# A change to a kernel

A Trainium2 kernel in Tile. Each change is traced through the code before it is run; then its result is given, and at the end why.

## The inputs

From the reference program:

~~~python
D_MODEL = 1024
BATCH = 1
SEQ = 512
DEPTH = 2
N_A = DEPTH // 2
N_B = DEPTH - N_A
DIFF_HEADS = 8
DIFF_HEAD_DIM = 64
DIFF_V_DIM = 2 * DIFF_HEAD_DIM
DIFF_QK_WIDTH = DIFF_HEADS * 2 * DIFF_HEAD_DIM
DIFF_V_WIDTH = DIFF_HEADS * DIFF_V_DIM
MLA_HEADS = 8
MLA_NOPE = 128
MLA_ROPE = 64
MLA_V = 128
Q_LORA = 384
KV_LORA = 256
D_FF = 4 * D_MODEL
ROPE_THETA = 10000.0
EPS = 1e-6
SUBLN_EPS = 1e-5
Q_BLOCK = 128
kernel_name = "yoco_diffattn_mla_hybrid"
_drawn_inputs = setup_inputs
def setup_inputs(seed: int = 0) -> dict:
    key = jax.random.key(seed)
    ks = jax.random.split(key, 24)
    return {
        "x": jax.random.normal(ks[0], (BATCH, SEQ, D_MODEL), jnp.float32),
        "attn_norm_g": _g(ks[1], (DEPTH, D_MODEL)),
        "w_qkv_a": _w(ks[2], (N_A, D_MODEL, 2 * DIFF_QK_WIDTH + DIFF_V_WIDTH), D_MODEL),
        "lambda_q1": 0.1 * jax.random.normal(ks[3], (N_A, DIFF_HEAD_DIM), jnp.float32),
        "lambda_k1": 0.1 * jax.random.normal(ks[4], (N_A, DIFF_HEAD_DIM), jnp.float32),
        "lambda_q2": 0.1 * jax.random.normal(ks[5], (N_A, DIFF_HEAD_DIM), jnp.float32),
        "lambda_k2": 0.1 * jax.random.normal(ks[6], (N_A, DIFF_HEAD_DIM), jnp.float32),
        "subln_g": _g(ks[7], (N_A, DIFF_V_DIM)),
        "w_o_a": _w(ks[8], (N_A, DIFF_V_WIDTH, D_MODEL), DIFF_V_WIDTH),
        "kv_in_norm_g": _g(ks[9], (D_MODEL,)),
        "w_dkv": _w(ks[10], (D_MODEL, KV_LORA + MLA_ROPE), D_MODEL),
        "kv_norm_g": _g(ks[11], (KV_LORA,)),
        "w_ukv": _w(ks[12], (KV_LORA, MLA_HEADS * (MLA_NOPE + MLA_V)), KV_LORA),
        "w_dq": _w(ks[13], (N_B, D_MODEL, Q_LORA), D_MODEL),
        "q_norm_g": _g(ks[14], (N_B, Q_LORA)),
        "w_uq": _w(ks[15], (N_B, Q_LORA, MLA_HEADS * (MLA_NOPE + MLA_ROPE)), Q_LORA),
        "w_o_b": _w(ks[16], (N_B, MLA_HEADS * MLA_V, D_MODEL), MLA_HEADS * MLA_V),
        "mlp_norm_g": _g(ks[17], (DEPTH, D_MODEL)),
        "w_up": _w(ks[18], (DEPTH, D_MODEL, D_FF), D_MODEL),
        "w_down": _w(ks[19], (DEPTH, D_FF, D_MODEL), D_FF),
        "final_norm_g": _g(ks[20], (D_MODEL,)),
    }
def setup_inputs(seed=0):
    import zlib
    import numpy as np
    out = dict(_drawn_inputs(seed))
    spreads = {}
    factors = {'lambda_q1': 2.863,
     'lambda_q2': 8.0,
     'subln_g': 3.788,
     'kv_in_norm_g': 8.0,
     'kv_norm_g': 8.0,
     'q_norm_g': 8.0,
     'mlp_norm_g': 2.678,
     'final_norm_g': 2.941}
    for name, (base, spread) in spreads.items():
        noise = np.random.default_rng([zlib.crc32(name.encode()), seed]).standard_normal(out[name].shape)
        drawn = base * np.exp(spread * noise) if base else spread * noise
        out[name] = __import__('jax').numpy.asarray(drawn.astype(out[name].dtype))
    for name, factor in factors.items():
        out[name] = (out[name] * factor).astype(out[name].dtype)
    return out
~~~

## The kernel

This version passes the check below.

~~~python
import math
from contextlib import ExitStack
import numpy as np
import concourse.bass as bass
import concourse.tile as tile
from concourse import mybir
from concourse._compat import with_exitstack
F32 = mybir.dt.float32
F32R = mybir.dt.float32r
AF = mybir.ActivationFunctionType
ALU = mybir.AluOpType
P = 128
T = 512
NT = T // P
D = 1024
KD = D // P
DFF = 4096
NH = 8
HD = 64
EPS = 1e-6
SUBLN_EPS = 1e-5
LAMBDA_INIT = 0.8 - 0.6 * math.exp(-0.3 * 0)
SCALE_A = HD ** -0.5
SCALE_B = (128 + 64) ** -0.5
MASKED = -1e30
KEY_RESTS = 3
G_ATTN_A, G_ATTN_B, G_MLP_A, G_MLP_B, G_KVIN, G_KV, G_Q, G_SUB = 0, 8, 16, 24, 32, 40, 42, 45
G_ROWS = 46
class Engines:
    class Ordered:
        def __init__(self, owner, engine):
            self.owner, self.engine = owner, engine
        def __getattr__(self, name):
            op = getattr(self.engine, name)
            if name == "dma_start" or not self.owner.kept:
                return op
            def call(*args, **kw):
                return self.owner.tc.keep_in_program_order(op(*args, **kw))
            return call
    def __init__(self, tc):
        self.tc, self.kept = tc, False
        self.sync = tc.nc.sync
        self.vector, self.scalar, self.tensor, self.gpsimd = (
            self.Ordered(self, e) for e in (tc.nc.vector, tc.nc.scalar, tc.nc.tensor, tc.nc.gpsimd))
class Weights:
    RAW, DEPTH = 4, 3
    def __init__(self, nc, pool, size):
        self.nc, self.pool, self.size = nc, pool, size
        self.specs, self.raws, self.parts = [], [], []
        self.taken = self.split = 0
        self.eng = nc.vector
    def add(self, name, shape, loads, beside=False, outs=None, eng=None):
        self.specs.append((name, shape, loads, beside, outs, eng or self.eng))
        return len(self.specs) - 1
    def tile(self, dt, name, tag, shape, bufs):
        n = shape[1] * shape[2]
        assert n <= self.size, (name, shape)
        t = self.pool.tile([P, self.size], dt, name=name, tag=tag, bufs=bufs)
        return t[:, :n].rearrange("p (a b) -> p a b", b=shape[2])
    def load(self, upto):
        while len(self.raws) < min(upto, len(self.specs)):
            name, shape, loads, *_ = self.specs[len(self.raws)]
            raw = self.tile(F32, name + "r", "raw", shape, self.RAW)
            for to, src in loads:
                self.nc.sync.dma_start(raw[to], src)
            self.raws.append(raw)
    def prep_h(self, upto):
        while len(self.parts) < min(upto, len(self.specs)):
            n = len(self.parts)
            self.load(n + 1)
            name, shape, _, beside, outs, eng = self.specs[n]
            h = self.tile(F32R, name + "h", "wh", (P, shape[1], shape[2] * (2 if beside else 1)), self.DEPTH)
            l = h if beside else self.tile(F32R, name + "l", "wl", shape, self.DEPTH)
            for d, v in outs or [(lambda t: t[:, :, :shape[2]], lambda t: t)]:
                self.nc.scalar.copy(d(h), v(self.raws[n]))
            self.parts.append((h, l))
    def prep(self, upto):
        self.prep_h(upto)
        while self.split < min(upto, len(self.specs)):
            n = self.split
            name, shape, _, beside, outs, eng = self.specs[n]
            h, l = self.parts[n]
            to = l[:, :, shape[2]:] if beside else l
            for d, v in outs or [(lambda t: t[:, :, :shape[2]], lambda t: t)]:
                eng.tensor_sub(d(to), v(self.raws[n]), d(h).bitcast(F32))
            self.raws[n] = None
            self.split += 1
            self.load(n + 1 + self.RAW)
    def get(self, n):
        assert n == self.taken, (n, self.taken, self.specs[n][0])
        self.taken += 1
        self.prep(n + 1)
        got, self.parts[n] = self.parts[n], None
        return got
    def ahead(self):
        self.prep(self.taken + 1)
class Filler:
    def __init__(self, jobs):
        self.gen = self.chain(jobs)
        self.left = sum(c for c, _ in jobs)
        self.debt = 0.0
    @staticmethod
    def chain(jobs):
        for _, job in jobs:
            yield from job()
    def pull(self, us):
        self.debt += us
        while self.debt > 0:
            c = next(self.gen, None)
            if c is None:
                self.left = self.debt = 0.0
                return
            self.debt -= c
            self.left -= c
    def drain(self):
        self.pull(1e9)
class Later:
    def __init__(self):
        self.now, self.count, self.due = 0.0, 0, []
    def add(self, us, fn):
        self.count += 1
        self.due.append((self.now + us, self.count, fn))
        self.due.sort(key=lambda d: d[:2])
    def spent(self, us):
        self.now += us
        while self.due and self.due[0][0] <= self.now:
            self.due.pop(0)[2]()
    def flush(self):
        while self.due:
            self.due.pop(0)[2]()
class Weave:
    def __init__(self, later):
        self.active, self.later, self.fill = [], later, None
    def tick(self, share, fill):
        n = max(1, len(self.active))
        for t in list(self.active):
            if next(t, StopIteration) is StopIteration:
                self.active.remove(t)
            else:
                fill.pull(share / n)
        if not self.active:
            fill.pull(share)
    def run(self, tasks, per, fill, marks):
        total, n = fill.left, 0
        self.fill = fill
        while n < len(tasks) * per or self.active:
            if n % per == 0 and n < len(tasks) * per:
                self.active.insert(0, tasks[n // per])
            (n0, us0), (n1, us1) = next(((p, q) for p, q in zip(marks, marks[1:]) if n < q[0]), (marks[-1],) * 2)
            target = us1 if n1 == n0 else us0 + (us1 - us0) * (n + 1 - n0) / (n1 - n0)
            self.tick(max(0.0, target - (total - fill.left)), fill)
            n += 1
        fill.drain()
    def need(self, there):
        while not there():
            if self.fill.left > 0:
                self.fill.pull(3 * PASS * 512)
            else:
                self.later.flush()
def side(jobs, task, every):
    fill = Filler(jobs)
    while next(task, StopIteration) is not StopIteration:
        fill.pull(every)
    fill.drain()
ALL = slice(None)
UNIT = 1152
PASS = 0.000422
POOL, DVE = (lambda nc: nc.gpsimd), (lambda nc: nc.vector)
SPACE = 0.5
OUT_US = (2.3, 2.6)
ROPE_US = (7, 9.0)
AT_TABLES = 3.5
AT_B = (6.5, 10.0)
AT_U = (19.0, 22.0)
AT_C = (29.0, 30.5)
ROPE_E = (POOL, POOL)
W_E = POOL
FIRST_E = (DVE, DVE, DVE, POOL, DVE, POOL)
FIRST_BE = (DVE, DVE, DVE, POOL)
LAT_E = (DVE, DVE)
KV_TAGS = ("tr", "s")
V0_TAGS = ("o", "s")
QR_TAG = "tr"
OP_TAGS = ("acc", "s", "acc", "s", "acc")
FIRST_A, FIRST_B = 8.0, 6.0
LAG_A = (2, 1, 2, 2)
LAG_B = (1, 1, 2, 2)
LAG_N = (2, 2, 4, 1)
MARKS_A = ((0, 8.0), (56, 104.0), (76, 128.0))
MARKS_B = ((0, 3.0), (24, 22.5), (36, 36.2), (48, 38.0), (70, 54.0))
ORDER_A = (1, 2, 4, 3, 9, 5, 10, 6, 11, 7)
@with_exitstack
def trunk(ctx: ExitStack, tc: tile.TileContext, io: dict, out: bass.AP):
    nc = Engines(tc)
    PSUM = bass.MemoryType.PSUM
    const = ctx.enter_context(tc.tile_pool(name="const", bufs=1))
    wp = ctx.enter_context(tc.tile_pool(name="wp", bufs=1))
    ap = ctx.enter_context(tc.tile_pool(name="ap", bufs=1))
    ps = ctx.enter_context(tc.tile_pool(name="ps", bufs=1, space=PSUM))
    NBIG = 43
    BANKS = {"acc": 3, "s": 2, "tr": 2, "o": 1}
    def big(name, dt=F32):
        return ap.tile([P, T], dt, name=name, tag="big", bufs=NBIG)
    def small(name, n=8):
        return ap.tile([P, n], F32, name=name, tag="small", bufs=48)
    def bank(name, tag):
        return ps.tile([P, T], F32, name=name, tag=tag, bufs=BANKS[tag])
    def xs_set(name):
        t = [[ap.tile([P, 4, T], F32R, name=f"{name}{n}{m}", tag="xs", bufs=4) for m in "hl"] for n in range(2)]
        return t, [tuple(t[c // 4][m][:, c % 4, :] for m in range(2)) for c in range(KD)]
    W = Weights(nc, wp, UNIT)
    later = Later()
    weave = Weave(later)
    def w_view(w, c0, n, k0, nk):
        return w.rearrange("(k p) m -> p k m", p=P)[:, k0:k0 + nk, c0:c0 + n]
    def w_unit(w, c0, n, k0, nk, name, **kw):
        return W.add(name, (P, nk, n), [((ALL,), w_view(w, c0, n, k0, nk))], **kw)
    turned = [(lambda t: t.rearrange("p k (m j z) -> p (k m) j z", z=2, j=HD // 2),
               lambda t: t.rearrange("p k (m z j) -> p (k m) j z", z=2, j=HD // 2))]
    def w_units(w, c0, n, name, k0=0, nk=KD, step=4, **kw):
        return [(w_unit(w, c0, n, k, min(step, k0 + nk - k), f"{name}_{k}", **kw), k - k0, min(step, k0 + nk - k))
                for k in range(k0, k0 + nk, step)]
    def rsqrt_cols(dst, ms, eps, scale=None):
        n = ms.shape[1]
        e = small("rs_e", n)
        if scale is None:
            nc.vector.tensor_scalar_add(e, ms, eps)
        else:
            nc.vector.tensor_scalar(e, ms, scale, eps, op0=ALU.mult, op1=ALU.add)
        nc.gpsimd.tensor_tensor(dst, e, mhalf.to_broadcast([P, n]), op=ALU.pow)
    def transposes(dst, src_of, n=NT):
        for i in range(n):
            nc.tensor.transpose(dst[:, i * P:(i + 1) * P], src_of(i), ident)
    def row_wide(cols, name):
        wide = big(name + "_w")
        nc.vector.tensor_copy(wide.rearrange("p (i q) -> p i q", q=P),
                              cols.unsqueeze(2).to_broadcast([P, NT, P]))
        return wide
    def row_ps(wide, name):
        dst = bank(name + "_ps", "tr")
        transposes(dst, lambda i: wide[:, i * P:(i + 1) * P])
        return dst
    def split_into(h, l, src, scale=None):
        if scale is None:
            nc.scalar.copy(h, src)
            nc.vector.tensor_sub(l, src, h.bitcast(F32))
        else:
            nc.scalar.activation(h, src, AF.Copy, scale=scale)
            nc.vector.scalar_tensor_tensor(l, src, scale, h.bitcast(F32), op0=ALU.mult, op1=ALU.subtract)
    def split(src, name, scale=None):
        h, l = big(name + "h", F32R), big(name + "l", F32R)
        split_into(h, l, src, scale)
        return h, l
    def mm3(dst, a, b, start, stop):
        (ah, al), (bh, bl) = a, b
        nc.tensor.matmul(dst, ah, bh, start=start, stop=False)
        nc.tensor.matmul(dst, ah, bl, start=False, stop=False)
        nc.tensor.matmul(dst, al, bh, start=False, stop=stop)
        us = 3 * PASS * max(256, dst.shape[-1])
        later.spent(us)
        return us
    def sub(pair, *idx):
        return tuple(t[idx] for t in pair)
    def square_sum(src, accum, first, eng=POOL):
        if first:
            nc.scalar.activation(accum, src, AF.Square)
        else:
            sq = big("sq")
            nc.scalar.activation(sq, src, AF.Square)
            eng(nc).tensor_add(accum, accum, sq)
    def col_sums(src, dst, name):
        d = bank(name + "ps", "tr")
        for i in range(NT):
            nc.tensor.matmul(d[:, 2 * i:2 * i + 2], src[:, i * P:(i + 1) * P], ones[:, 0:2].bitcast(F32),
                             start=True, stop=True)
        nc.vector.tensor_copy(dst, d[:, 0:2 * NT:2])
    def project(units, xs, name, done, n_m=2):
        nk = sum(n for _, _, n in units)
        def job():
            dsts = [bank(f"{name}_{m}", "acc") for m in range(n_m)]
            for u, k0, n in units:
                w = W.get(u)
                for m in range(n_m):
                    for k in range(n):
                        yield mm3(dsts[m], sub(w, ALL, k, slice(m * P, (m + 1) * P)), xs[k0 + k],
                                  k0 + k == 0, k0 + k == nk - 1)
                        if m == k == 0:
                            W.ahead()
                    if k0 + n == nk:
                        done(m, dsts[m])
        return nk * n_m * 3 * PASS * T, job
    def values(units, wsel, xs, nk, rcol, got, name, tags=("acc", "acc")):
        def job(ws=None):
            if ws is None:
                ws = [(W.get(u), k0, n) for u, k0, n in units]
            for pr in range(2):
                vh, vl = big(f"{name}vh{pr}", F32R), big(f"{name}vl{pr}", F32R)
                dst = bank(f"{name}vps{pr}", tags[pr])
                for ii in range(2):
                    tok = slice((2 * pr + ii) * P, (2 * pr + ii + 1) * P)
                    for w, k0, n in ws:
                        for k in range(n):
                            yield mm3(dst[:, ii * 256:(ii + 1) * 256], sub(xs[k0 + k], ALL, tok),
                                      wsel(w, k), k0 + k == 0, k0 + k == nk - 1)
                for ii in range(2):
                    def part(ii=ii, dst=dst, vh=vh, vl=vl, pr=pr):
                        cols = slice(ii * 256, (ii + 1) * 256)
                        split_into(vh[:, cols], vl[:, cols], dst[:, cols],
                                   None if rcol is None else rcol[:, 2 * pr + ii:2 * pr + ii + 1])
                    later.add(ii * SPACE, part)
                later.add(SPACE, lambda vh=vh, vl=vl: got.append((vh, vl)))
                W.ahead()
        return nk * NT * 3 * PASS * 256, job
    def v_of(got):
        return lambda hh: lambda j: sub(got[j // 2], ALL, slice((j % 2) * 256 + hh * P, (j % 2) * 256 + (hh + 1) * P))
    def out_proj(w, heads, h0, n, finish, name, tags=("acc",)):
        step = 2
        units = [w_unit(w, m * P, step * P, h0, n, f"{name}w{h0}{m}") for m in range(0, KD, step)]
        def job():
            for at, u in enumerate(units):
                wu = W.get(u)
                for m in range(step):
                    c = step * at + m
                    dst = bank(f"{name}{h0}{c}", tags[c % len(tags)])
                    for k in range(n):
                        yield mm3(dst, sub(wu, ALL, k, slice(m * P, (m + 1) * P)), heads[h0 + k], k == 0, k == n - 1)
                        if m == k == 0:
                            W.ahead()
                    nc.vector.tensor_add(res[:, c, :], dst, res[:, c, :])
                    if finish is not None:
                        finish(c)
        return n * KD * 3 * PASS * T, job
    HALVES = (slice(0, HD), slice(HD, P))
    key_heads = [0]
    key_rests = [[const.tile([P, T], F32R, name=f"krest{n}{c}") for c in range(2)] for n in range(KEY_RESTS)]
    for pair in key_rests:
        for c in range(2):
            nc.gpsimd.memset(pair[c][HALVES[1 - c], :].bitcast(F32), 0.0)
    def stack_q(t, name):
        got = [big(f"{name}s{c}", F32R) for c in range(2)]
        def step(c):
            own, other, s = HALVES[c], HALVES[1 - c], got[c]
            nc.scalar.copy(s[own, :], t[own, :])
            nc.vector.tensor_sub(s[other, :], t[own, :], s[own, :].bitcast(F32))
        return got, [lambda: step(0), lambda: step(1)]
    def stack_k(t, name):
        got = [[big(f"{name}d{c}", F32R) for c in range(2)], key_rests[key_heads[0] % len(key_rests)]]
        key_heads[0] += 1
        def step(c):
            own, other = HALVES[c], HALVES[1 - c]
            s, rest = got[0][c], got[1][c]
            nc.scalar.copy(s[own, :], t[own, :])
            nc.scalar.copy(s[other, :], t[own, :])
            nc.vector.tensor_sub(rest[own, :], t[own, :], s[own, :].bitcast(F32))
        return got, [lambda: step(0), lambda: step(1)]
    def plain(t, name):
        h, l = big(name + "h", F32R), big(name + "l", F32R)
        return (h, l), [lambda: split_into(h, l, t)]
    def mm2(dst, q, k, rest, tok, n, start):
        nc.tensor.matmul(dst, q[:, tok], k[:, :n], start=start, stop=False)
        nc.tensor.matmul(dst, q[:, tok], rest[:, :n], start=False, stop=True)
        later.spent(2 * PASS * max(256, n))
    def rope(src, tabs, got, name, parts=plain):
        cosr, sinr = tabs
        t, sw = big(name + "t"), big(name + "sw")
        def turn():
            ROPE_E[0](nc).tensor_mul(sw, sw, sinr)
        later.add(0, lambda: nc.vector.stream_shuffle(sw, src, [r ^ 1 for r in range(32)]))
        later.add(SPACE, lambda: nc.vector.tensor_mul(t, src, cosr))
        later.add(2 * SPACE, turn)
        later.add(ROPE_US[0], lambda: ROPE_E[1](nc).tensor_add(t, t, sw))
        def done():
            pair, steps = parts(t, name)
            for n, step in enumerate(steps + [lambda: got.append(pair)]):
                later.add(min(n, len(steps) - 1) * SPACE, step)
        later.add(ROPE_US[1], done)
    def tables(rb, name):
        cosr, sinr = big(name + "c"), big(name + "s")
        nc.vector.tensor_mul(cosr, cos0, rb)
        nc.vector.tensor_mul(sinr, sin0, rb)
        return cosr, sinr
    def wait(ticks):
        for _ in range(ticks):
            yield
    def softmax_parts(s, i, scale, total, name):
        n = P * (i + 1)
        st = small(name + "st", 1)
        sm = big(name + "sm")
        nc.vector.tensor_tensor_reduce(
            sm[:, :n], s[:, :n], mask[:, T - n:], -scale, 3e38, ALU.add, ALU.min, st)
        nc.scalar.activation(sm[:, :n], sm[:, :n], AF.Exp, bias=st, scale=-1.0, accum_out=total)
        return sm
    class Head:
        def __init__(self, name, at, quarter, hh):
            self.name, self.at, self.quarter, self.hh = name, at, quarter, hh
            self.o = self.a = None
    def attend(hd, a, i, lag):
        name, gq, ii = hd.name, i // 2, i % 2
        if ii == 0:
            hd.a = [ap.tile([P, 4, 2 * P], F32R, name=f"{name}at{n}{gq}", tag=f"at{n}", bufs=2) for n in "hl"]
        ath, atl = hd.a
        tr = bank(f"{name}tr{i}", "tr")
        transposes(tr, lambda j: a[:, j * P:(j + 1) * P], i + 1)
        cols = (ALL, slice(0, i + 1), slice(ii * P, (ii + 1) * P))
        src = tr[:, :(i + 1) * P].rearrange("p (j q) -> p j q", q=P)
        nc.scalar.copy(ath[cols], src)
        nc.vector.tensor_sub(atl[cols], src, ath[cols].bitcast(F32))
        if ii == 0:
            return
        yield from wait(lag)
        if gq == 0:
            hd.o = bank(name + "o", "o")
        weave.need(lambda: len(hd.quarter.v) == 2)
        vs = hd.quarter.vs(hd.hh)
        for j in range(i + 1):
            lo = P if j == i else 0
            mm3(hd.o[:, gq * 2 * P + lo:(gq + 1) * 2 * P], vs(j), (ath[:, j, lo:], atl[:, j, lo:]), j == 0, j == i)
    def task_a(hd, i, heads):
        name, n, tok = hd.name, P * (i + 1), slice(i * P, (i + 1) * P)
        qt = hd.quarter
        weave.need(lambda: len(qt.qs) > hd.hh and len(qt.ks) > hd.hh)
        q, k = qt.qs[hd.hh], qt.ks[hd.hh]
        if i == 0:
            hd.z = small(name + "z", 4)
        z0, z1 = hd.z[:, i:i + 1], small(name + "z1", 1)
        got = []
        for c in range(2):
            s = bank(f"{name}s{i}{c}", "s")
            mm2(s[:, :n], q[c], k[0][c], k[1][c], tok, n, True)
            got.append(softmax_parts(s, i, SCALE_A, (z0, z1)[c], f"{name}{i}{c}"))
        yield from wait(LAG_A[1])
        p0, p1 = got
        f = small(name + "f", 1)
        nc.vector.reciprocal(f, z1)
        nc.vector.tensor_scalar(f, f, z0, nlam, op0=ALU.mult, op1=ALU.mult)
        nc.vector.scalar_tensor_tensor(p0[:, :n], p1[:, :n], f, p0[:, :n], op0=ALU.mult, op1=ALU.add)
        yield from wait(LAG_A[2])
        yield from attend(hd, p0, i, LAG_A[3])
        if i < NT - 1:
            return
        yield from wait(LAG_N[0])
        osb = big(name + "osb")
        nc.scalar.copy(osb, hd.o)
        yield from wait(LAG_N[1])
        otok = bank(name + "otok", "tr")
        transposes(otok, lambda j: osb[:, j * P:(j + 1) * P])
        ss, r = small(name + "ss", 4), small(name + "r", 4)
        junk = big(name + "junk")
        for j in range(NT):
            cols = slice(j * P, (j + 1) * P)
            nc.scalar.activation(junk[:, cols], otok[:, cols], AF.Square, accum_out=ss[:, j:j + 1])
        e = small(name + "e", 4)
        nc.vector.scalar_tensor_tensor(e, hd.z, SUBLN_EPS, hd.z, op0=ALU.mult, op1=ALU.mult)
        nc.vector.scalar_tensor_tensor(e, ss, 1.0 / P, e, op0=ALU.mult, op1=ALU.add)
        nc.gpsimd.tensor_tensor(r, e, mhalf.to_broadcast([P, 4]), op=ALU.pow)
        yield from wait(LAG_N[2])
        wide = row_wide(r, name + "rb")
        yield from wait(LAG_N[3])
        rbo = row_ps(wide, name + "rb")
        nc.vector.scalar_tensor_tensor(osb, osb, gsub, rbo, op0=ALU.mult, op1=ALU.mult)
        heads[hd.at] = split(osb, name + "on")
    def task_b(hd, i, heads):
        name, n, tok = hd.name, P * (i + 1), slice(i * P, (i + 1) * P)
        qt = hd.quarter
        weave.need(lambda: len(qt.qs) > hd.hh and len(qt.ks) > hd.hh and qt.qr and krs)
        s = bank(f"{name}s{i}", "s")
        mm3(s[:, :n], sub(qt.qs[hd.hh], ALL, tok), sub(qt.ks[hd.hh], ALL, slice(0, n)), True, False)
        mm2(s[:, :n], qt.qr[0][hd.hh], *krs[0], tok, n, False)
        tot, rcp = small(name + "tot", 1), small(name + "rc", 1)
        p = softmax_parts(s, i, SCALE_B, tot, f"{name}{i}")
        yield from wait(LAG_B[1])
        nc.vector.reciprocal(rcp, tot)
        nc.vector.tensor_scalar_mul(p[:, :n], p[:, :n], rcp)
        yield from wait(LAG_B[2])
        yield from attend(hd, p, i, LAG_B[3])
        if i == NT - 1:
            yield from wait(LAG_N[0])
            heads[hd.at] = split(hd.o, name + "on")
    w_qkv = io["w_qkv_a"].rearrange("o d m -> (o d) m")
    w_oa = io["w_o_a"].rearrange("o d m -> (o d) m")
    w_dkv, w_ukv = io["w_dkv"], io["w_ukv"]
    w_dq = io["w_dq"].rearrange("o d m -> (o d) m")
    w_uq = io["w_uq"].rearrange("o d m -> (o d) m")
    w_ob = io["w_o_b"].rearrange("o d m -> (o d) m")
    class Quarter:
        def __init__(self):
            self.qs, self.ks, self.v = [], [], []
            self.vs = v_of(self.v)
            self.qr = []
    xs_a, xs_m0, xs_q, xs_kv, xs_m1 = [], [], [], [], []
    rt, heads_a, heads_b = [], [None] * NH, [None] * NH
    r0 = small("r0", 4)
    def v_job(qt):
        return values(w_units(w_qkv, 2 * D + 256 * qt, 256, f"wv{qt}"), lambda w, k: sub(w, ALL, k),
                      xs_a, KD, r0, quarters_a[qt].v, f"va{qt}")
    def qk_jobs(h):
        q = quarters_a[h // 2]
        return [project(w_units(w_qkv, at + P * h, P, f"w{nm}{h}", step=KD, outs=turned), xs_a, f"{nm}{h}",
                        lambda m, dst, nm=nm, got=got, parts=parts: rope(dst, rt, got, f"{nm}{h}", parts), n_m=1)
                for at, nm, got, parts in ((0, "q", q.qs, stack_q), (D, "k", q.ks, stack_k))]
    def split_for(xm, gi, ssq):
        def finish(c):
            split_into(*xm[c], res[:, c, :], g(gi + c))
            square_sum(res[:, c, :], ssq[0], c == 0)
        return finish
    ssq_m0, ssq_b, ssq_m1 = [], [], []
    W.eng = W_E(nc)
    quarters_a = [Quarter() for _ in range(4)]
    first_a = [v_job(0)]
    first_a += qk_jobs(0)
    fill_a = []
    for n in ORDER_A:
        fill_a += qk_jobs(n) if n < NH else [v_job(n - NH)]
    for u, e in enumerate(FIRST_E):
        W.specs[u] = W.specs[u][:-1] + (e(nc),)
    fill_a.append(out_proj(w_oa, heads_a, 0, 4, None, "oa"))
    W.eng = nc.vector
    last_a = [out_proj(w_oa, heads_a, 4, 4, split_for(xs_m0, G_MLP_A, ssq_m0), "oa", OP_TAGS)]
    r2b = []
    def hidden(w_up, xs, half, hid, name):
        def done(m, dst):
            a = big(name + "a")
            nc.scalar.activation(a, dst, AF.Relu)
            nc.vector.tensor_mul(a, dst, a)
            hid.append(split(a, name + "h"))
        return [project(w_units(w_up, half * 2048 + mp * 256, 256, f"{name}u{half}{mp}"), xs, f"{name}u{half}{mp}", done)
                for mp in range(8)]
    def down_features(w_dn, hid, half, finish, name):
        def done(mp, m, dst):
            c = 2 * mp + m
            t = big(name + "t")
            nc.vector.tensor_mul(t, dst, r2b[0])
            (nc.gpsimd if half == 0 else nc.vector).tensor_add(res[:, c, :], res[:, c, :], t)
            if finish is not None:
                finish(c)
        return [project(w_units(w_dn, mp * 256, 256, f"{name}d{half}{mp}", k0=16 * half, nk=16), hid, f"{name}d{half}{mp}",
                        lambda m, dst, mp=mp: done(mp, m, dst)) for mp in range(4)]
    def finish_b(c):
        split_into(*xs_q[c], res[:, c, :], g(G_ATTN_B + c))
        xs_kv.append(split(res[:, c, :], f"xkv{c}", g(G_KVIN + c)))
        square_sum(res[:, c, :], ssq_b[0], c == 0)
    hid0 = [[], []]
    up0, down0 = [None, None], [None, None]
    for half in range(2):
        up0[half] = hidden(io["w_up"][0], xs_m0, half, hid0[half], "m0")
        down0[half] = down_features(io["w_down"][0], hid0[half], half, finish_b if half else None, "m0")
    us, cs, raw_u, raw_c = [], [], [], []
    ssq_u, ssq_c = [], []
    krs, tkq = [], {}
    def raw_latent(to, gains, ssq):
        def done(m, dst):
            t = big(f"lat{gains}{m}")
            nc.scalar.activation(t, dst, AF.Copy, scale=g(gains + m))
            to.append(t)
            square_sum(dst, ssq[0], m == 0, LAT_E[1])
        return done
    dq = project(w_units(w_dq, 0, 384, "wdq", step=3), xs_q, "dq", raw_latent(raw_u, G_Q, ssq_u), n_m=3)
    dkv = project(w_units(w_dkv, 0, 256, "wdkv"), xs_kv, "dkv", raw_latent(raw_c, G_KV, ssq_c))
    kr_u = w_unit(w_dkv, 256, HD, 0, KD, "wkr", beside=True,
                  outs=[(lambda t: t[:, :, :HD].rearrange("p k (j z) -> p k j z", z=2),
                         lambda t: t.rearrange("p k (z j) -> p k j z", z=2))])
    def kr_done(dst):
        lo, kr = big("krlo"), big("kr")
        nc.scalar.copy(lo[0:HD, :], dst[HD:P, :])
        nc.vector.tensor_add(kr[0:HD, :], dst[0:HD, :], lo[0:HD, :])
        nc.scalar.copy(kr[HD:P, :], kr[0:HD, :])
        rope(kr, tkq["k"], krs, "kr")
    def kr_job():
        w, _ = W.get(kr_u)
        dst = bank("kr_ps", "acc")
        for k in range(KD):
            xh, xl = xs_kv[k]
            if k:
                nc.tensor.matmul(dst[0:HD, :], w[:, k, 0:HD], xl, start=False, stop=False)
            nc.tensor.matmul(dst, w[:, k, :], xh, start=k == 0, stop=k == KD - 1)
            if k == 0:
                nc.tensor.matmul(dst[0:HD, :], w[:, k, 0:HD], xl, start=False, stop=False)
            later.spent(2 * PASS * T)
            yield 2 * PASS * T
            if k == 0:
                W.ahead()
        kr_done(dst)
    krj = (2 * KD * PASS * T, kr_job)
    def kvq_jobs(qt):
        q = Quarter()
        def pairs(w, k, at):
            return sub(w, ALL, k, slice(at, at + P))
        def heads_mul(kind, units, sel, xin, nk, got, nm):
            def job():
                w = W.get(units)
                for hh in range(2):
                    dst = bank(f"{nm}{qt}{hh}", KV_TAGS[hh % len(KV_TAGS)] if qt == 0 else "acc")
                    for k in range(nk):
                        yield mm3(dst, pairs(w, k, sel(hh)), xin[k], k == 0, k == nk - 1)
                    if hh == 0:
                        W.ahead()
                    got.append(split(dst, f"{nm}{qt}{hh}"))
                if kind == "q":
                    dst = bank(f"qr{qt}", QR_TAG if qt == 0 else "acc")
                    for k in range(nk):
                        yield mm3(dst, pairs(w, k, 2 * P), xin[k], k == 0, k == nk - 1)
                    rope(dst, (cos0, sin0), q.qr, f"qr{qt}", stack_q)
                else:
                    w4 = tuple(t.rearrange("p k (h m) -> p k h m", h=2) for t in w)
                    _, v = values(None, lambda w, k: sub(w, ALL, k, ALL, slice(P, 2 * P)), xin, nk, None, q.v, f"vb{qt}", V0_TAGS if qt == 0 else ("acc", "acc"))
                    yield from v([(w4, 0, nk)])
            return (2 * nk + (nk if kind == "q" else nk * 2)) * 3 * PASS * T, job
        outs = [
            (lambda t: t[:, :, 0:2 * P].rearrange("p k (h m) -> p k h m", h=2),
             lambda t: t.rearrange("p k (h m) -> p k h m", h=2)[:, :, :, 0:P]),
        ] + [
            (lambda t, h=h: t[:, :, 2 * P + h * HD:2 * P + (h + 1) * HD].rearrange("p k (j z) -> p k j z", z=2),
             lambda t, h=h: t[:, :, h * (P + HD) + P:(h + 1) * (P + HD)].rearrange("p k (z j) -> p k j z", z=2))
            for h in range(2)
        ]
        uq = w_unit(w_uq, 384 * qt, 384, 0, 3, f"wuq{qt}", outs=outs)
        ukv = w_unit(w_ukv, 512 * qt, 512, 0, 2, f"wukv{qt}")
        return q, [heads_mul("q", uq, lambda hh: hh * P, us, 3, q.qs, "qn"),
                   heads_mul("kv", ukv, lambda hh: hh * 2 * P, cs, 2, q.ks, "kn")]
    W.eng = W_E(nc)
    quarters_b, fill_b = [], []
    n_first_b = len(W.specs)
    q, first_b = kvq_jobs(0)
    quarters_b.append(q)
    for qt in range(3):
        q, js = kvq_jobs(qt + 1)
        quarters_b.append(q)
        fill_b += js
    for u, e in enumerate(FIRST_BE):
        W.specs[n_first_b + u] = W.specs[n_first_b + u][:-1] + (e(nc),)
    fill_b.append(out_proj(w_ob, heads_b, 0, 4, None, "ob"))
    W.eng = nc.vector
    last_b = [out_proj(w_ob, heads_b, 4, 4, split_for(xs_m1, G_MLP_B, ssq_m1), "ob", OP_TAGS)]
    hid1 = [[], []]
    r2c = small("r2c", 4)
    rtok = []
    fss = const.tile([P, NT, 2], F32, name="fss")
    fr = const.tile([P, NT], F32, name="fr")
    out_d = out.rearrange("o (i p) d -> (o i) p d", p=P)
    def down_tokens(w_dn, hid, half, fc, last):
        units = [(w_unit(w_dn, fc * T, T, 16 * half + k, 2, f"m1d{half}{fc}_{k}"), k) for k in range(0, 16, 2)]
        tags = ("s", "s", "tr", "tr") if (half + fc) % 2 else ("acc", "acc", "acc", "o")
        late = 2 if last else 0
        def job():
            dsts = [bank(f"m1d{half}{fc}{i}", t) for i, t in enumerate(tags)]
            def mul(i, w, k):
                for kk in range(2):
                    yield mm3(dsts[i], sub(hid[k + kk], ALL, slice(i * P, (i + 1) * P)), sub(w, ALL, kk),
                              k + kk == 0, k + kk == 15)
            for u, k in units[:8 - late]:
                w = W.get(u)
                for i in range(NT):
                    yield from mul(i, w, k)
                    if i == 1:
                        W.ahead()
                    if k == 14:
                        token_done(i, dsts[i], half, fc)
            ws = [(W.get(u), k) for u, k in units[8 - late:]]
            for i in range(NT if late else 0):
                for w, k in ws:
                    yield from mul(i, w, k)
                token_done(i, dsts[i], half, fc)
        return 16 * NT * 3 * PASS * T, job
    def token_done(i, dst, half, fc):
        t = rtok[i][fc]
        nc.vector.scalar_tensor_tensor(t, dst, r2c[:, i:i + 1], t, op0=ALU.mult, op1=ALU.add)
        if half == 0:
            return
        junk = big("fjunk")
        nc.scalar.activation(junk, t, AF.Square, accum_out=fss[:, i, fc:fc + 1])
        if fc == 0:
            nc.gpsimd.tensor_mul(t, t, gfin[:, :T])
            nc.vector.tensor_scalar(fss[:, i, 0:1], fss[:, i, 0:1], 1.0 / D, EPS, op0=ALU.mult, op1=ALU.add)
            return
        e, f = small("fe", 1), fr[:, i:i + 1]
        nc.vector.tensor_scalar(e, fss[:, i, 1:2], 1.0 / D, fss[:, i, 0:1], op0=ALU.mult, op1=ALU.add)
        nc.gpsimd.tensor_tensor(f, e, mhalf, op=ALU.pow)
        def out_first():
            o0 = rtok[i][0]
            nc.scalar.activation(o0, o0, AF.Copy, scale=f)
            nc.scalar.dma_start(out_d[i][:, :T], o0)
        def out_second():
            nc.vector.scalar_tensor_tensor(t, t, f, gfin[:, T:], op0=ALU.mult, op1=ALU.mult)
            nc.sync.dma_start(out_d[i][:, T:], t)
        later.add(OUT_US[0], out_first)
        later.add(OUT_US[1], out_second)
    up1, down1 = [None, None], [None, None]
    for half in range(2):
        up1[half] = hidden(io["w_up"][1], xs_m1, half, hid1[half], "m1")
        down1[half] = [down_tokens(io["w_down"][1], hid1[half], half, fc, half == 1 and fc == 1) for fc in range(2)]
    x_d = io["x"].rearrange("o (i p) d -> (o i) p d", p=P)
    xt = [[big(f"xt{i}{n}") for n in range(2)] for i in range(NT)]
    def load_x(i, eng):
        for n in range(2):
            eng.dma_start(xt[i][n], x_d[i][:, n * T:(n + 1) * T])
    ident = const.tile([P, P], F32, name="ident")
    gcol = const.tile([P, G_ROWS], F32, name="gcol")
    cos0 = const.tile([P, T], F32, name="cos0")
    sin0 = const.tile([P, T], F32, name="sin0")
    mask = const.tile([P, T], F32, name="mask")
    lam4 = const.tile([P, 4, HD], F32, name="lam4")
    gfin = const.tile([P, D], F32, name="gfin")
    def gain_rows(to, *names):
        at = 0
        for name, n in names:
            src = io[name]
            if len(src.shape) == 2:
                src = src.rearrange("l d -> (l d)")
            nc.sync.dma_start(to[at:at + n, :], src.rearrange("(r p) -> r p", p=P))
            at += n
    def gain_cols(rows, n, at):
        gps = bank(f"gps{at}", "o")
        nc.tensor.transpose(gps[:, :n], rows, ident[:n, :n])
        nc.scalar.copy(gcol[:, at:at + n], gps[:, :n])
    def g(i):
        return gcol[:, i:i + 1]
    grow_attn = const.tile([16, P], F32, name="grow_attn")
    grow_rest = const.tile([G_ROWS - 16, P], F32, name="grow_rest")
    nc.scalar.dma_start(ident, io["c_ident"])
    gain_rows(grow_attn, ("attn_norm_g", 16))
    load_x(0, nc.sync)
    W.load(1)
    load_x(1, nc.sync)
    W.load(2)
    for i in range(2, NT):
        load_x(i, nc.sync)
    W.load(4)
    gain_rows(grow_rest, ("mlp_norm_g", 16), ("kv_in_norm_g", 8), ("kv_norm_g", 2), ("q_norm_g", 3), ("subln_g", 1))
    nc.sync.dma_start(cos0, io["c_cos"])
    nc.sync.dma_start(sin0, io["c_sin"])
    nc.sync.dma_start(mask, io["c_mask"])
    for n, name in enumerate(("lambda_q1", "lambda_k1", "lambda_q2", "lambda_k2")):
        nc.sync.dma_start(lam4[:, n, :], io[name].broadcast_to([P, HD]))
    nc.sync.dma_start(gfin, io["final_norm_g"].rearrange("(o d) -> o d", o=1).broadcast_to([P, D]))
    mhalf = const.tile([P, 1], F32, name="mhalf")
    nc.kept = True
    nc.vector.memset(mhalf, -0.5)
    ones = const.tile([P, P], F32R, name="ones")
    nc.vector.memset(ones.bitcast(F32), 1.0)
    lexp = const.tile([P, 2], F32, name="lexp")
    nc.scalar.activation(lexp[:, 0:1], mhalf, AF.Exp)
    gain_cols(grow_attn, 16, G_ATTN_A)
    res = const.tile([P, KD, T], F32, name="res")
    xa, pairs_a = xs_set("xa")
    xs_a += pairs_a
    ss0 = small("ss0", 8)
    def turn_x(i):
        tok = slice(i * P, (i + 1) * P)
        trs = [bank(f"xT{i}{n}", "s" if i % 2 else "tr") for n in range(2)]
        for n in range(2):
            transposes(trs[n], lambda c: xt[i][n][:, c * P:(c + 1) * P])
        yield
        tr4 = [t.rearrange("p (c q) -> p c q", q=P) for t in trs]
        x4 = [big(f"x32{i}{n}").rearrange("p (c q) -> p c q", q=P) for n in range(2)]
        for n in range(2):
            gains = gcol[:, G_ATTN_A + 4 * n:G_ATTN_A + 4 * n + 4]
            nc.vector.tensor_mul(x4[n], tr4[n], gains.unsqueeze(2).to_broadcast([P, 4, P]))
        if i == 0:
            W.prep_h(1)
        else:
            nc.vector.tensor_copy(res[:, 0:4, tok], tr4[0])
        for n in range(2):
            nc.scalar.copy(xa[n][0][:, :, tok], x4[n])
        if i == 0:
            W.prep(1)
        for n, eng in enumerate((nc.gpsimd, nc.vector) if i == 0 else (nc.vector, nc.gpsimd)):
            h, l = xa[n]
            eng.tensor_sub(l[:, :, tok], x4[n], h[:, :, tok].bitcast(F32))
        if i == 0:
            nc.vector.tensor_copy(res[:, 0:4, tok], tr4[0])
            W.prep(2)
        nc.scalar.copy(res[:, 4:8, tok], tr4[1])
        yield
    def sum_x(i):
        junk = big(f"junk{i}")
        for n in range(2):
            nc.scalar.activation(junk, xt[i][n], AF.Square, accum_out=ss0[:, 2 * i + n:2 * i + n + 1])
        if i % 2:
            ms = small("ms0", 2)
            nc.vector.tensor_add(ms, ss0[:, 2 * i - 2:2 * i + 2:2], ss0[:, 2 * i - 1:2 * i + 2:2])
            rsqrt_cols(r0[:, i - 1:i + 1], ms, EPS, 1.0 / D)
    fill = Filler(first_a)
    v_tile = first_a[0][0] / NT
    turns = [turn_x(i) for i in range(NT)]
    for i in (0, 0, 1, 1):
        next(turns[i])
    fill.pull(0.5 * v_tile)
    next(turns[2])
    fill.pull(0.5 * v_tile)
    next(turns[3])
    next(turns[2])
    next(turns[3])
    W.prep(3)
    sum_x(0)
    sum_x(1)
    fill.pull(v_tile)
    sum_x(2)
    sum_x(3)
    fill.pull(v_tile)
    gain_cols(grow_rest, G_ROWS - 16, 16)
    wide = row_wide(r0, "rb0")
    lprod = const.tile([P, 2, HD], F32, name="lprod")
    lsum = const.tile([P, 2], F32, name="lsum")
    nc.vector.tensor_mul(lprod, lam4[:, 0::2, :], lam4[:, 1::2, :])
    nc.vector.reduce_sum(lsum, lprod, axis=mybir.AxisListType.X)
    nc.scalar.activation(lexp, lsum, AF.Exp)
    nlam = const.tile([P, 1], F32, name="nlam")
    nc.vector.tensor_sub(nlam, lexp[:, 1:2], lexp[:, 0:1])
    nc.vector.tensor_scalar_add(nlam, nlam, -LAMBDA_INIT)
    gsub = const.tile([P, 1], F32, name="gsub")
    nc.vector.tensor_scalar_mul(gsub, g(G_SUB), 1.0 - LAMBDA_INIT)
    fill.pull(v_tile)
    nc.kept = False
    fill.pull(AT_TABLES)
    rt += tables(row_ps(wide, "rb0"), "ta")
    fill.drain()
    tasks = [task_a(hd, i, heads_a) for hd in (Head(f"a{h}", h, quarters_a[h // 2], h % 2) for h in range(NH))
             for i in range(NT)]
    fill = Filler(fill_a)
    fill.pull(FIRST_A)
    weave.run(tasks, LAG_A[0], fill, MARKS_A)
    _, pairs_m = xs_set("xm")
    xs_m0 += pairs_m
    ssq_m0.append(big("ssq_m0"))
    Filler(last_a).drain()
    def mlp_scale(ssq, r2, name):
        ssc, r = small(name + "ssc", 4), small(name + "r", 4)
        col_sums(ssq, ssc, name + "cs")
        rsqrt_cols(r, ssc, EPS, 1.0 / D)
        nc.vector.tensor_mul(r2, r, r)
        yield
    def scale0():
        yield
        pair = split(ssq_m0[0], "m0cs")
        yield
        sums = bank("m0sums", "tr")
        for n, part in enumerate(pair):
            nc.tensor.matmul(sums, ones, part, start=n == 0, stop=n == 1)
        t = big("m0r2b")
        nc.vector.tensor_scalar(t, sums, 1.0 / D, EPS, op0=ALU.mult, op1=ALU.add)
        nc.vector.reciprocal(t, t)
        r2b.append(t)
    side(up0[0], scale0(), 10.0)
    Filler(down0[0] + up0[1]).drain()
    _, pairs_q = xs_set("xq")
    xs_q += pairs_q
    ssq_b.append(big("ssq_b"))
    Filler(down0[1]).drain()
    rB, r2B = small("rB", 4), small("r2B", 4)
    ssq_u.append(big("ssq_u"))
    ssq_c.append(big("ssq_c"))
    def scale_b():
        s = small("bssc", 4)
        col_sums(ssq_b[0], s, "csb")
        rsqrt_cols(rB, s, EPS, 1.0 / D)
        nc.vector.tensor_mul(r2B, rB, rB)
        w = row_wide(rB, "rbB")
        yield
        tkq["k"] = tables(row_ps(w, "rbB"), "tk")
    def latent(raw, to, ssq, n, name):
        t, r = small(name + "s", 4), small(name + "r", 4)
        col_sums(ssq[0], t, name + "cs")
        nc.vector.tensor_mul(t, t, r2B)
        rsqrt_cols(r, t, EPS, 1.0 / n)
        nc.vector.tensor_mul(r, r, rB)
        w = row_wide(r, name + "rb")
        yield
        row = big(name + "rbs")
        nc.scalar.copy(row, row_ps(w, name + "rb"))
        for m, x in enumerate(raw):
            LAT_E[0](nc).tensor_mul(x, x, row)
            to.append(split(x, f"{name}{m}"))
    def stages(gen, *at):
        for us in at:
            later.add(us, lambda: next(gen, None))
    stages(scale_b(), *AT_B)
    stages(latent(raw_u, us, ssq_u, 384, "lq"), *AT_U)
    stages(latent(raw_c, cs, ssq_c, 256, "lc"), *AT_C)
    Filler([dq, dkv, krj] + first_b).drain()
    tasks = [task_b(hd, i, heads_b) for hd in (Head(f"b{h}", h, quarters_b[h // 2], h % 2) for h in range(NH))
             for i in range(NT)]
    fill = Filler(fill_b)
    fill.pull(FIRST_B)
    weave.run(tasks, LAG_B[0], fill, MARKS_B)
    _, pairs_m = xs_set("xn")
    xs_m1 += pairs_m
    ssq_m1.append(big("ssq_m1"))
    Filler(last_b).drain()
    def scale1():
        yield
        yield from mlp_scale(ssq_m1[0], r2c, "m1")
        for i in range(NT):
            rtok.append([big(f"rt{i}{n}") for n in range(2)])
            for n in range(2):
                tr = bank(f"rT{i}{n}", "tr")
                transposes(tr, lambda c: res[:, 4 * n + c, i * P:(i + 1) * P])
                nc.scalar.copy(rtok[i][n], tr)
                yield
    side(up1[0], scale1(), 4.0)
    Filler(down1[0] + up1[1] + down1[1][:1]).drain()
    nc.kept = True
    Filler(down1[1][1:]).drain()
    later.flush()
_INS = [
    "x", "attn_norm_g", "w_qkv_a", "lambda_q1", "lambda_k1", "lambda_q2", "lambda_k2", "subln_g", "w_o_a",
    "kv_in_norm_g", "w_dkv", "kv_norm_g", "w_ukv", "w_dq", "q_norm_g", "w_uq", "w_o_b",
    "mlp_norm_g", "w_up", "w_down", "final_norm_g",
]
def _constants():
    f = np.float32
    pos = np.arange(T, dtype=f)
    inv = (f(10000.0) ** (-np.arange(0, HD, 2, dtype=f) / f(HD))).astype(f)
    ang = (pos[:, None] * inv[None, :]).astype(f)
    cos, sin = np.cos(ang).astype(f).T, np.sin(ang).astype(f).T
    mask = np.zeros((P, T), f)
    mask[:, T - P:] = np.where(np.arange(P)[None, :] <= np.arange(P)[:, None], f(0), f(MASKED))
    return {
        "c_ident": np.eye(P, dtype=f),
        "c_cos": np.ascontiguousarray(np.tile(np.repeat(cos, 2, axis=0), (2, 1))),
        "c_sin": np.ascontiguousarray(np.tile(np.stack([-sin, sin], axis=1).reshape(HD, T), (2, 1))),
        "c_mask": mask,
    }
def kernel(**inputs):
    import concourse.bacc as bacc
    from concourse.bass_utils import run_bass_kernel_spmd
    nc = bacc.Bacc("TRN2", target_bir_lowering=False, num_devices=1, dynamic_dma_scratch_size=1024)
    arrays, io = {}, {}
    given = {n: np.ascontiguousarray(inputs[n]) for n in _INS}
    given.update(_constants())
    for name, a in given.items():
        arrays[f"in_{name}"] = a
        io[name] = nc.dram_tensor(f"in_{name}", a.shape, mybir.dt.from_np(a.dtype), kind="ExternalInput").ap()
    out = nc.dram_tensor("out", (1, T, D), F32, kind="ExternalOutput").ap()
    with tile.TileContext(nc) as tc:
        trunk(tc, io, out)
    r = run_bass_kernel_spmd(nc, [arrays], core_ids=[0])
    return r.results[0]["out"]
~~~

## The check

Each version is built for the chip and then run in the instruction-level simulator with its race detector on. The run must end, and the outputs must be finite and agree with the reference within bounds. A version can fail by a data race, a semaphore race, a deadlock, NaN or inf, wrong values, a read of memory that it has not written, or a refusal by the build. The simulator fills memory that was never written with NaN and refuses most reads of bytes that still belong to an earlier tile. Tile gives a tile its slot at its first write; tiles of one tag take their slots in the order in which the code first writes them, while other ready work may be reordered; a deadlock over slots is found when the kernel is built. The race detector takes semaphore waits and drains, with what follows from them, as order. Queue order serves between TensorE's matmuls and transposes, except in the row-tile case below; on another engine it does not order a compute instruction's write after an earlier compute instruction's read, whatever the distance. It also counts as data races, when nothing orders them, two engines on one PSUM bank and 32-partition quadrant, reads included; two matmuls from different row tiles of one tiling mode into one bank and quadrant; and two Pool instructions in which different Q7 cores both read or both write the same 16 partitions, the cores being counted from each operand's start partition. A wait on an engine's compute instruction covers its earlier compute instructions. Most reads of SBUF or PSUM bytes last written under another tensor's name are refused, padding included.

## Change 1, to the kernel above

~~~diff
--- before.py
+++ after.py
@@ -23,7 +23,7 @@
 SCALE_A = HD ** -0.5
 SCALE_B = (128 + 64) ** -0.5
 MASKED = -1e30
-KEY_RESTS = 3
+KEY_RESTS = 4
 G_ATTN_A, G_ATTN_B, G_MLP_A, G_MLP_B, G_KVIN, G_KV, G_Q, G_SUB = 0, 8, 16, 24, 32, 40, 42, 45
 G_ROWS = 46
 class Engines:
@@ -247,8 +247,8 @@
         else:
             nc.scalar.activation(h, src, AF.Copy, scale=scale)
             nc.vector.scalar_tensor_tensor(l, src, scale, h.bitcast(F32), op0=ALU.mult, op1=ALU.subtract)
-    def split(src, name, scale=None):
-        h, l = big(name + "h", F32R), big(name + "l", F32R)
+    def split(src, name, scale=None, tiles=None):
+        h, l = tiles or (big(name + "h", F32R), big(name + "l", F32R))
         split_into(h, l, src, scale)
         return h, l
     def mm3(dst, a, b, start, stop):
@@ -331,7 +331,7 @@
                         finish(c)
         return n * KD * 3 * PASS * T, job
     HALVES = (slice(0, HD), slice(HD, P))
-    key_heads = [0]
+    key_heads, keys_read = [], set()
     key_rests = [[const.tile([P, T], F32R, name=f"krest{n}{c}") for c in range(2)] for n in range(KEY_RESTS)]
     for pair in key_rests:
         for c in range(2):
@@ -344,8 +344,10 @@
             nc.vector.tensor_sub(s[other, :], t[own, :], s[own, :].bitcast(F32))
         return got, [lambda: step(0), lambda: step(1)]
     def stack_k(t, name):
-        got = [[big(f"{name}d{c}", F32R) for c in range(2)], key_rests[key_heads[0] % len(key_rests)]]
-        key_heads[0] += 1
+        at, old = len(key_heads), key_heads[-len(key_rests):]
+        assert at < len(key_rests) or old[0] in keys_read, "the slot's last keys are still to be read"
+        got = [[big(f"{name}d{c}", F32R) for c in range(2)], key_rests[at % len(key_rests)]]
+        key_heads.append(int(name[1:]))
         def step(c):
             own, other = HALVES[c], HALVES[1 - c]
             s, rest = got[0][c], got[1][c]
@@ -428,6 +430,8 @@
             s = bank(f"{name}s{i}{c}", "s")
             mm2(s[:, :n], q[c], k[0][c], k[1][c], tok, n, True)
             got.append(softmax_parts(s, i, SCALE_A, (z0, z1)[c], f"{name}{i}{c}"))
+        if i == NT - 1:
+            keys_read.add(hd.at)
         yield from wait(LAG_A[1])
         p0, p1 = got
         f = small(name + "f", 1)
@@ -522,7 +526,7 @@
             a = big(name + "a")
             nc.scalar.activation(a, dst, AF.Relu)
             nc.vector.tensor_mul(a, dst, a)
-            hid.append(split(a, name + "h"))
+            hid.append(split(a, name + "h", tiles=key_rests[len(hid)] if len(hid) < len(key_rests) else None))
         return [project(w_units(w_up, half * 2048 + mp * 256, 256, f"{name}u{half}{mp}"), xs, f"{name}u{half}{mp}", done)
                 for mp in range(8)]
     def down_features(w_dn, hid, half, finish, name):
@@ -545,6 +549,7 @@
         up0[half] = hidden(io["w_up"][0], xs_m0, half, hid0[half], "m0")
         down0[half] = down_features(io["w_down"][0], hid0[half], half, finish_b if half else None, "m0")
     us, cs, raw_u, raw_c = [], [], [], []
+    spare_pairs = list(key_rests)
     ssq_u, ssq_c = [], []
     krs, tkq = [], {}
     def raw_latent(to, gains, ssq):
@@ -669,7 +674,7 @@
         junk = big("fjunk")
         nc.scalar.activation(junk, t, AF.Square, accum_out=fss[:, i, fc:fc + 1])
         if fc == 0:
-            nc.gpsimd.tensor_mul(t, t, gfin[:, :T])
+            nc.gpsimd.tensor_mul(t, t, gfin[0][:, :T])
             nc.vector.tensor_scalar(fss[:, i, 0:1], fss[:, i, 0:1], 1.0 / D, EPS, op0=ALU.mult, op1=ALU.add)
             return
         e, f = small("fe", 1), fr[:, i:i + 1]
@@ -680,7 +685,7 @@
             nc.scalar.activation(o0, o0, AF.Copy, scale=f)
             nc.scalar.dma_start(out_d[i][:, :T], o0)
         def out_second():
-            nc.vector.scalar_tensor_tensor(t, t, f, gfin[:, T:], op0=ALU.mult, op1=ALU.mult)
+            nc.vector.scalar_tensor_tensor(t, t, f, gfin[0][:, T:], op0=ALU.mult, op1=ALU.mult)
             nc.sync.dma_start(out_d[i][:, T:], t)
         later.add(OUT_US[0], out_first)
         later.add(OUT_US[1], out_second)
@@ -699,7 +704,7 @@
     sin0 = const.tile([P, T], F32, name="sin0")
     mask = const.tile([P, T], F32, name="mask")
     lam4 = const.tile([P, 4, HD], F32, name="lam4")
-    gfin = const.tile([P, D], F32, name="gfin")
+    gfin = []
     def gain_rows(to, *names):
         at = 0
         for name, n in names:
@@ -731,7 +736,6 @@
     nc.sync.dma_start(mask, io["c_mask"])
     for n, name in enumerate(("lambda_q1", "lambda_k1", "lambda_q2", "lambda_k2")):
         nc.sync.dma_start(lam4[:, n, :], io[name].broadcast_to([P, HD]))
-    nc.sync.dma_start(gfin, io["final_norm_g"].rearrange("(o d) -> o d", o=1).broadcast_to([P, D]))
     mhalf = const.tile([P, 1], F32, name="mhalf")
     nc.kept = True
     nc.vector.memset(mhalf, -0.5)
@@ -869,7 +873,7 @@
         nc.scalar.copy(row, row_ps(w, name + "rb"))
         for m, x in enumerate(raw):
             LAT_E[0](nc).tensor_mul(x, x, row)
-            to.append(split(x, f"{name}{m}"))
+            to.append(split(x, f"{name}{m}", tiles=spare_pairs.pop(0) if spare_pairs else None))
     def stages(gen, *at):
         for us in at:
             later.add(us, lambda: next(gen, None))
@@ -897,6 +901,8 @@
                 nc.scalar.copy(rtok[i][n], tr)
                 yield
     side(up1[0], scale1(), 4.0)
+    gfin.append(ap.tile([P, D], F32, name="gfin", tag="atl", bufs=2))
+    nc.sync.dma_start(gfin[0], io["final_norm_g"].rearrange("(o d) -> o d", o=1).broadcast_to([P, D]))
     Filler(down1[0] + up1[1] + down1[1][:1]).drain()
     nc.kept = True
     Filler(down1[1][1:]).drain()
~~~

### Trace

1. The diff, hunk by hunk.
- `KEY_RESTS` goes from 3 to 4: one more pair of [P, T] F32R const tiles, and two more Pool memsets.
- `split` takes an optional `tiles` pair in place of two "big" tiles.
- `key_heads` becomes an empty list that takes head numbers, and `keys_read` a set. `stack_k` asserts and indexes by `at`. `task_a` adds to `keys_read`.
- `hidden` puts its first four splits into `key_rests[0..3]`.
- `spare_pairs = list(key_rests)`, popped by `latent`.
- `gfin` leaves const, becomes a list, and is allocated late in `ap` under tag "atl" and filled by a sync DMA.

2. Space. The new pair is 2 tiles x 512 x 4 B = 4096 B per partition. The removed const `gfin` was 1024 x 4 = 4096 B. The new `gfin` lies in tag "atl", whose tiles are [P, 4, 256] F32R = 4096 B, so the slot does not grow. The net change is 0 B.

3. Python of `stack_k`. `int(name[1:])` needs a name such as "k3". `rope(dst, rt, got, f"{nm}{h}", parts)` binds `nm` by default and `h` as the argument of `qk_jobs`, giving "k0".."k7". The rope of "kr" uses the default `plain`, so `int("r")` is never reached. The B queries use `stack_q`. The conversion is sound.

4. Does the assert fire? `ORDER_A` gives keys in the order 0,1,2,4,3,5,6,7. For at = 4 (head 3), `old` is heads 0,1,2,4, so head 0 must be read. For at = 5 (head 5) it is head 1, for at = 6 (head 6) head 2, and for at = 7 (head 7) head 4.
A qk job of one head costs 2 x 8 x 3 x 0.000422 x 512 = 10.4 us, and a v job also 10.4. Cumulative fill: head 1 at 10.4, head 2 at 20.7, head 4 at 31.1, head 3 at 41.5, v1 at 51.9, head 5 at 62.2, v2 at 72.6, head 6 at 83, v3 at 93.3, head 7 at 103.7.
The target at tick n is 8 + 96(n+1)/56. Head 3's projection ends near n = 18, and its keys come about 9 us later. With two ticks per task, head 0's last task enters at n = 6. Head 5 falls near n = 31 against head 1's n = 14, head 6 near 43 against head 2's 22, and head 7 near 55 against head 4's task 19, at n = 38.
Could `weave.need` pull a key job far ahead? Head 1 is wanted at n = 8 with 23 us of fill, head 2 at n = 16 with 37, and head 3 at n = 24 with 51, so pulls stay short. The assert holds with a wide margin.

5. Is `keys_read.add(hd.at)` placed after all reads of that head's keys? Tasks i = 0..3 enter in order, each emits both `mm2` calls before its first yield, and the add follows them for i = 3. All eight pairs of matmuls precede it. Tile then orders the overwriting `tensor_sub` behind these reads.

6. Zero halves. `mm2` reads `rest[:, :n]` on all 128 partitions, so the half that `stack_k` does not write must stay zero. The fourth pair is memset in the same loop as the others, with `HALVES[1 - c]`. Four pairs serve eight heads, and each `rest[own, :]` has the same `c` and so the same half. The first full overwrite is in `hidden` for m0, emitted after `weave.run` of A and `last_a`. No `stack_k` runs afterwards, so losing the zeros hurts nothing.

7. Pool hazards. Do the new writers add Pool accesses to these tiles? `split_into` uses `nc.scalar.copy` and `nc.vector.tensor_sub`, neither on Pool. The extra memsets go to their own tiles. The later ACT write over the Pool-written half is a write after write that Tile tracks.

8. m0 hidden lifetimes. `hid0[0]` entries 0..3 take `key_rests[0..3]`, the index being `len(hid)` before the append. Entries 4..15 go to "big". `Filler(down0[0] + up0[1])` chains jobs in order, so all four `down0[0]` jobs emit their reads of half 0 before the first `done` of `up0[1]` rewrites pair 0. Then `Filler(down0[1]).drain()` reads half 1's pairs. Each rewrite waits only on earlier-emitted matmuls, so values are right.

9. Latents. `stages(...)` are queued after `down0[1]` is drained, so the first `spare_pairs.pop(0)` comes later than all reads of `hid0[1]`. `us` takes three pairs at AT_U (22), and `cs` takes the fourth and then a "big" pair at AT_C (30.5). Who overwrites them before quarter 3's jobs read them? Only `hidden` for m1 writes these tiles again. It is emitted by `side(up1[0], ...)`, after the B weave, whose `run` ends in `fill.drain()` and so emits every `kvq_jobs` read. The lifetimes are disjoint.

10. m1. `hid1[0]` goes into the pairs, is read by both `down1[0]` jobs, then `up1[1]` rewrites them and `down1[1]` reads. The chain `down1[0] + up1[1] + down1[1][:1]` keeps that order. `sub(hid[k + kk], ALL, ...)` works on the returned tuple. Both tiles are F32R, written by ACT and DVE as F32R outputs just as the "big" ones are, so matmul operands stay legal.

11. `gfin` lifetime. The tag: `tag=f"at{n}"` for n in "hl" gives "ath" and "atl", so "atl" with bufs=2 matches. The slot it takes belonged to a late B attention tile, whose readers, `mm3` in `attend`, were all emitted in the B weave. No later tile takes "atl", so the slot is not needed by anything the DMA depends on. The slot release orders the DMA behind those matmuls.

12. Is `gfin` written whole and before its first read? The DMA fills [P, D], all 4096 B, under the name gfin. `token_done` returns early for half 0, so its first read is in `down1[1][:1]`, emitted after `gfin.append` and the DMA. `gfin[0][:, T:]` is read in `out_second` through `later`, flushed at the end. Does the region with `nc.kept = True` matter? It keeps only engine ops in order, and the DMA was traced before it, so nothing traced before waits on that region. The Trainium skill (DMA: Bandwidth & Descriptors) requires the full completion count before a dependent read; Tile emits that wait for the Pool and DVE reads.

13. "big" slots. Fewer tiles take this tag: four pairs fewer per hidden half, and four fewer among the latents. The order of the remaining first writes is unchanged. The new dependencies through const tiles all point backwards in program order, and with fewer tiles in the tag its pressure falls.

14. Weighing. The riskiest new access is the reuse of `key_rests` as latents across the whole B phase. It is closed by the `fill.drain()` in `Weave.run`, before `side(up1[0], ...)`. The assert was the other candidate, and its margin is many ticks. Space is neutral, and PSUM is untouched. The forecast is that the version passes.

Verdict before the run: it passes the check (chance of passing: 92 in 100).

### Result

The version passed the check.

## Why change 1 passed

A near version deadlocked:

~~~text
DeadlockException: Deadlock detected!
Tile xkv3l_5032 (needed by I-5034, InstTensorScalarPtr from kernel.py::249) is waiting for a slot of tag 'big' of pool 'ap' (bufs=41); all of that tag's slots are held by m0hh_4188, m0hh_4207, m0hh_4264, m0hh_4283, m0hh_4340, m0hh_4359, m0hh_4416, m0hh_4435, m0hh_4492, m0hh_4511, m0hh_4568, m0hh_4587, m0hh_4644, m0hh_4663, m0hh_4720, m0hh_4739, m0hl_4189, m0hl_4208, m0hl_4265, m0hl_4284, m0hl_4341, m0hl_4360, m0hl_4417, m0hl_4436, m0hl_4493, m0hl_4512, m0hl_4569, m0hl_4588, m0hl_4645, m0hl_4664, m0hl_4721, m0hl_4740, m0r2b_3154, ssq_b_4747, xkv0h_4863, xkv0l_4864, xkv1h_4885, xkv1l_4886, xkv2h [cut]
[cut]
~~~

From that version to this one (the hunks that bear on the fault; 6 others are left out):

~~~diff
--- before.py
+++ after.py
@@ -198,5 +198,5 @@
     ap = ctx.enter_context(tc.tile_pool(name="ap", bufs=1))
     ps = ctx.enter_context(tc.tile_pool(name="ps", bufs=1, space=PSUM))
-    NBIG = 41
+    NBIG = 43
     BANKS = {"acc": 3, "s": 2, "tr": 2, "o": 1}
     def big(name, dt=F32):
@@ -527,5 +527,5 @@
             nc.scalar.activation(a, dst, AF.Relu)
             nc.vector.tensor_mul(a, dst, a)
-            hid.append(split(a, name + "h"))
+            hid.append(split(a, name + "h", tiles=key_rests[len(hid)] if len(hid) < len(key_rests) else None))
         return [project(w_units(w_up, half * 2048 + mp * 256, 256, f"{name}u{half}{mp}"), xs, f"{name}u{half}{mp}", done)
                 for mp in range(8)]
~~~

The place that the near version's message shows to be short is the "big" tag during `Filler(down0[1]).drain()`, where `finish_b` adds an `xkv` pair per feature while `hid0[1]` is still to be read by later down jobs.

The near version's message counts it out: 32 `m0h` tiles, `m0r2b`, `ssq_b` and, with the cut end likely `xkv2l` and `xkv3h`, seven `xkv` tiles make 41, all of `NBIG = 41`. `xkv3l` waits for a slot. By Tile's order of first writes, the next `t` in `done` waits behind it, so likely no "acc" bank of the third down job is emptied. The fourth job needs two banks of three, and only its matmuls can finish the reads of the hidden tiles. That closes the cycle.

Here `tiles=key_rests[len(hid)] if len(hid) < len(key_rests) else None` takes eight of the 32 tiles out of the tag, and there are 43 slots. When `xkv3l` is wanted, 24 + 2 + 7 = 33 are held; with all six pairs before the last down job, 24 + 2 + 12 = 38, leaving five for `t` and `sq`.

The kernel before change 1 kept all 32 in "big" and passed with 43: `xkv3l` made 42, and one slot remained for the next `t` to empty a bank. So for the slots either difference alone likely suffices. The rule is Tile's slot rule, seen in the message.

On a chip. No chip run of this version is shown, and a pass in the simulator leaves that open.

The trace in hindsight. Step 4 has false tick numbers: `weave.run` measures its target from `total = fill.left`, taken after `fill.pull(FIRST_A)` has already pulled 8 us, so the cumulative fill at tick n is 16 + 96(n+1)/56, not 8 + 96(n+1)/56. The projections of heads 3, 5, 6 and 7 then end near n = 14, 26, 38 and 50, not 18, 31, 43 and 55; the margins are about five ticks smaller, and its conclusion that the assert holds stands. Step 13 decided it: "Fewer tiles take this tag: four pairs fewer per hidden half, and four fewer among the latents". That holds, but it gave no count at the m0 down projection, where the near version stuck, and step 14 named the latents' reuse of `key_rests` as the riskiest access instead. Recounted: key heads 0, 1, 2, 4, 3, 5, 6, 7; 10.4 us per head; head 5's projection near n = 26 against head 1's last task at n = 14; space net 0 B. The pass settles that the assert in step 4 holds, the lifetimes in steps 8 and 9, and the "atl" slot for `gfin` in step 11 for this schedule. No step rested on left-out lines.

To carry over. When a change moves long-lived tiles into or out of a shared tag, count the slots held where one stage's results pile up before the previous stage's tiles are last read, and check that a slot remains for the temporary that empties the PSUM bank.
